# A change to a kernel

A Trainium2 kernel in Tile for eight cores. Each change is traced through the code before it is run; then its result is given, and at the end why.

## The inputs

From the reference program:

~~~python
D_MODEL = 1024
BATCH = 1
SEQ = 256
DEPTH = 2
GRID_W = 64
CTX_LEN = 256
HEAD_DIM = 64
ATTN_WIDTH = D_MODEL // 2
N_Q_HEADS = ATTN_WIDTH // HEAD_DIM
N_KV_HEADS = 2
Q_GROUP = N_Q_HEADS // N_KV_HEADS
KV_WIDTH = N_KV_HEADS * HEAD_DIM
ATTN_SCALE = HEAD_DIM ** -0.5
Q_BLOCK = 128
ROPE_THETA = 10000.0
POOL_WINDOWS = (2, 4, 8, 16)
POOL_WIDTH = D_MODEL - ATTN_WIDTH
POOL_GROUP_DIM = POOL_WIDTH // len(POOL_WINDOWS)
IN_A_WIDTH = ATTN_WIDTH + 2 * KV_WIDTH + POOL_WIDTH
OUT_A_WIDTH = ATTN_WIDTH + POOL_WIDTH
CHUNK = 128
GMLP_WIDTH = D_MODEL
GMLP_GROUPS = 8
GMLP_GROUP_DIM = GMLP_WIDTH // GMLP_GROUPS
D_FF = 2816
N_MOD = 9
EPS = 1e-6
N_EVEN = (DEPTH + 1) // 2
N_ODD = DEPTH // 2
kernel_name = "hybrid_attn_pool_gmlp_dit_trunk"
_drawn_inputs = setup_float32
def setup_float32(seed: int = 0) -> dict:
    key = jax.random.key(0)
    ks = jax.random.split(key, 20)
    f32 = jnp.float32
    def nrm(k, shape, fan_in):
        return jax.random.normal(k, shape, f32) * (fan_in ** -0.5)
    def gain(k, shape):
        return 1.0 + 0.05 * jax.random.normal(k, shape, f32)
    return {
        "x": jax.random.normal(ks[0], (BATCH, SEQ, D_MODEL), f32),
        "c": jax.random.normal(ks[1], (BATCH, D_MODEL), f32),
        "ctx": jax.random.normal(ks[2], (BATCH, CTX_LEN, D_MODEL), f32),
        "c_ctx": jax.random.normal(ks[3], (D_MODEL,), f32),
        "w_mod": 0.5 * nrm(ks[4], (DEPTH, D_MODEL, N_MOD * D_MODEL), D_MODEL),
        "b_mod": 0.01 * jax.random.normal(ks[5], (DEPTH, N_MOD * D_MODEL), f32),
        "norm_g": gain(ks[6], (DEPTH, 3, D_MODEL)),
        "ffn_w13": nrm(ks[7], (DEPTH, 2, D_MODEL, 2 * D_FF), D_MODEL),
        "ffn_w2": nrm(ks[8], (DEPTH, 2, D_FF, D_MODEL), D_FF),
        "w_in_a": nrm(ks[9], (N_EVEN, D_MODEL, IN_A_WIDTH), D_MODEL),
        "qk_norm_g": gain(ks[10], (N_EVEN, 2, HEAD_DIM)),
        "pool_w": nrm(ks[11], (N_EVEN, len(POOL_WINDOWS), POOL_GROUP_DIM, POOL_GROUP_DIM), POOL_GROUP_DIM),
        "pool_scale": gain(ks[12], (N_EVEN, POOL_WIDTH)),
        "w_out_a": nrm(ks[13], (N_EVEN, OUT_A_WIDTH, D_MODEL), OUT_A_WIDTH),
        "w_in_c": nrm(ks[14], (N_ODD, D_MODEL, 2 * GMLP_WIDTH), D_MODEL),
        "v_norm_g": gain(ks[15], (N_ODD, GMLP_WIDTH)),
        "w_sp": nrm(ks[16], (N_ODD, GMLP_GROUPS, CHUNK, CHUNK), CHUNK),
        "b_sp": gain(ks[17], (N_ODD, GMLP_GROUPS, CHUNK)),
        "w_out_c": nrm(ks[18], (N_ODD, GMLP_WIDTH, D_MODEL), GMLP_WIDTH),
    }
def setup_float32(seed=0):
    import zlib
    import numpy as np
    out = dict(_drawn_inputs(seed))
    spreads = {}
    factors = {'ctx': 5.028,
     'b_mod': 3.738,
     'qk_norm_g': 8.0,
     'pool_scale': 5.628,
     'v_norm_g': 5.251,
     'b_sp': 5.528}
    for name, (base, spread) in spreads.items():
        noise = np.random.default_rng([zlib.crc32(name.encode()), seed]).standard_normal(out[name].shape)
        drawn = base * np.exp(spread * noise) if base else spread * noise
        out[name] = __import__('jax').numpy.asarray(drawn.astype(out[name].dtype))
    for name, factor in factors.items():
        out[name] = (out[name] * factor).astype(out[name].dtype)
    return out
def setup_inputs():
    return {k: jnp.asarray(v).astype(jnp.bfloat16) for k, v in setup_float32(0).items()}
~~~

## The kernel

This version passes the check below. Parts that the changes do not touch are left out, as marked.

~~~python
import numpy as np
import ml_dtypes
from concourse import mybir, bass
from concourse.libnrt import PhysicalAddress, get_dma_mask_from_physical, logical_to_physical_core_id
BF = mybir.dt.bfloat16
F32 = mybir.dt.float32
AX = ("core_a", "core_b", "hbm")
ACT = mybir.ActivationFunctionType
ALU = mybir.AluOpType
XAX = mybir.AxisListType.X
EPS = 1e-6
D = 1024
# ... lines 13 to 27 left out
def _tables():
    half, grid = 32, 64
    inv = 10000.0 ** (-np.arange(0, half, 2, dtype=np.float32) / half)
# ... lines 31 to 60 left out
class Kern:
    def __init__(self, tc, ins, out):
        self.tc, self.nc, self.ins, self.out = tc, tc.nc, ins, out
        self.dmaq = self.nc.sync
    def xchg(self, src_of, dst, me_of):
        tc, nc, cc = self.tc, self.nc, self.cc
        sem = self.sems.pop(0)
# ... lines 68 to 85 left out
    def mod_xchg(self, i):
        tc, nc, cc = self.tc, self.nc, self.cc
        sem = self.sems.pop(0)
# ... lines 89 to 123 left out
    def build(self):
        tc, nc = self.tc, self.nc
        with tc.sbuf_pool(name="w", bufs=1) as self.wp, tc.sbuf_pool(name="s", bufs=1) as self.sb, \
                tc.psum_pool(name="ps", bufs=2) as self.ps:
            sb = self.sb
            stages = ["f0", "at", "f1", "f2", "gm", "f3"]
            self.ag, self.agb, self.st, self.sts = {}, {}, {}, {}
            AGS = [("f0", b) for b in ("C0", "C1", "X0", "X1")] + [("at", b) for b in ("C0", "C1", "X0", "X1")]
            AGS += [(s, b) for s in ("f1", "f2", "gm", "f3") for b in ("X0", "X1")]
            shared = []
            home = {("f1", "X0"): ("f0", "C0"), ("f1", "X1"): ("f0", "C1"), ("f2", "X0"): ("f0", "X0"), ("f2", "X1"): ("f0", "X1"),
                    ("gm", "X0"): ("at", "C0"), ("gm", "X1"): ("at", "C1"), ("f3", "X0"): ("at", "X0"), ("f3", "X1"): ("at", "X1")}
            for s, b in AGS:
# ... lines 137 to 142 left out
                if s != "f0":
                    self.st[s, b] = sb.tile([128, 8, 1], F32, name=f"st_{s}{b}")
                    self.sts[s, b] = sb.tile([128, 1], F32, name=f"sts_{s}{b}")
                    shared.append(self.st[s, b][:])
            self.st0 = sb.tile([128, 8, 4], F32, name="st0")
            self.recs = [sb.tile([128, 8, 128], BF, name=f"rec{i}") for i in range(4)]
            self.parts = [sb.tile([128, 8, 128], BF, name=f"part{i}") for i in range(4)]
            self.vst = {b: sb.tile([128, 8, 1], F32, name=f"vst{b}") for b in ("X0", "X1")}
            self.fin_t = {b: self.recs[2 + t] for t, b in enumerate(("X0", "X1"))}
# ... lines 152 to 157 left out
            with tc.collective(replica_groups=[list(range(8))], shared_outs=shared, sems=56) as cc:
                self.cc = cc
                self.sems = list(cc.sems)
                self.lsem = self.sems.pop()
# ... lines 162 to 171 left out
    def psm(self, shape, dt=F32, tag="m", name=None):
        return self.ps.tile(shape, dt, tag=tag, name=name or "psm", bufs=2 if tag in ("psD", "m") else 1)
    def loads(self):
        nc, sb, ins = self.nc, self.sb, self.ins
        self.depth, self.flight = 0, []
        self.late_fn = None
# ... lines 178 to 216 left out
        self.w13, self.w2 = {}, {}
# ... lines 218 to 231 left out
        def l2(i, f):
            if (i, f) == (1, 1):
                t = self.w2[0, 0]
# ... lines 235 to 237 left out
            self.w2[i, f] = t
# ... lines 239 to 262 left out
        self.wA = self.wp.tile([128, 8, 320], BF, name="wA")
# ... lines 264 to 266 left out
        q.dma_start(out=self.wA[:, :, 64:128], in_=wa[:, :, bass.ds(hkv * 64 + 512, 64)])
        q.dma_start(out=self.wA[:, :, 128:192], in_=wa[:, :, bass.ds(hkv * 64 + 640, 64)])
        q.dma_start(out=self.wA[:, :, 0:64], in_=wa[:, :, bass.ds(pid * 64, 64)])
        for k in (0, 4):
            q.dma_start(out=self.wA[:, k:k + 4, 192:320], in_=wa[:, k:k + 4, bass.ds(g * 128 + 768, 128)])
# ... lines 272 to 278 left out
        self.woA = self.wp.tile([128, D], BF, name="woA")
        for h in range(2):
            q.dma_start(out=self.woA[0:64, h * 512:(h + 1) * 512], in_=ins["w_out_a"][0][bass.ds(pid * 64, 64), bass.ds(cols[h], 512)])
            q.dma_start(out=self.woA[64:128, h * 512:(h + 1) * 512], in_=ins["w_out_a"][0][bass.ds(pid * 64 + 512, 64), bass.ds(cols[h], 512)])
# ... lines 283 to 297 left out
        self.woC = self.wp.tile([128, D], BF, name="woC")
        for h in range(2):
            q.dma_start(out=self.woC[:, h * 512:(h + 1) * 512], in_=ins["w_out_c"][0][:, bass.ds(cols[h], 512)])
        self.late = lambda: (l13(1, 1), l2(1, 1))
    def mods(self, i, js):
        nc = self.nc
        for j in js:
            p = self.psm([128, 2], name="pmod")
# ... lines 306 to 309 left out
            nc.vector.tensor_scalar(m[:], p[:], self.vT[:, i * 9 + j:i * 9 + j + 1], None, ALU.add)
    def modc(self, i, p=None, ts=None):
        nc = self.nc
        n = MG[i][2]
        p = p or self.psm([128, n, 2], name="pmodc")
# ... lines 315 to 322 left out
                self.nc.tensor.matmul(p[:, t, :], lhsT=self.wmc[i][:, k, t * 128:(t + 1) * 128], rhs=self.sc[:, :, k], start=k == 0 and t == 0, stop=k == 7 and t == n - 1)
    def modc_send(self, i, p):
        (self.nc.vector.tensor_copy if i == 2 else self.nc.scalar.copy)(out=self.msrc[i][:], in_=p[:])
        self.mod_xchg(i)
    def modc_fin(self, i):
        nc = self.nc
        L, j0, n = MG[i]
        m = self.sb.tile([128, n, 2], F32, name=f"mod_{i}")
        nc.vector.tensor_tensor(m[:], self.mdst[i][:], self.vT[:, L * 9 + j0:L * 9 + j0 + n].unsqueeze(2).broadcast_to([128, n, 2]), ALU.add)
        for t in range(n):
            self.m[L, j0 + t] = m[:, t, :]
        for nn in ((1,), (2,), (0, 1, 2))[i]:
            self.mkG(L, nn)
    def mkG(self, i, n):
        js, jh = 3 * n + 1, 3 * n
        g = self.sb.tile([128, 2], F32, name=f"G{i}{n}")
        self.nc.vector.tensor_scalar(g[:], self.m[i, js], 1.0, self.vT[:, 18 + i * 3 + n:19 + i * 3 + n], ALU.add, ALU.mult)
        self.G[i, n] = g
    def mkgate(self, i, j, half, ws=(0,)):
        for w in ws:
            t = self.sb.tile([128, 128], BF, name=f"dg{i}{j}{w}")
            self.nc.gpsimd.tensor_scalar(t[:], self.idb[:], self.m[i, j][:, w:w + 1], 0.5 if half else 1.0, ALU.mult, ALU.mult)
            self.gate[i, j, w] = t
    def shiftcol(self, s, blk, i, n):
        w = 1 if blk[0] == "C" else 0
        self.nc.gpsimd.tensor_copy(out=self.agb[s, blk][:, 128:129], in_=self.m[i, 3 * n][:, w:w + 1])
    def stat(self, s, blk):
        nc = self.nc
        p = self.psm([128, 1], name="pst")
        nc.tensor.matmul(p[:], lhsT=self.sq[s, blk][:], rhs=self.oneb[:], start=True, stop=True)
        nc.vector.tensor_scalar(self.sts[s, blk][:], p[:], EPS / 8, None, ALU.add)
        self.gather(self.sts[s, blk], self.st[s, blk])
    def rstd_of(self, s, blk, now=True):
        ss = self.ss[s, blk] = self.sb.tile([128, 1], F32, tag="ss", bufs=3, name="ss")
        self.nc.vector.tensor_reduce(ss[:], self.st[s, blk][:].rearrange("p a b -> p (a b)"), XAX, ALU.add)
        if now:
            self.rstd_pow(s, blk)
    def rstd_pow(self, s, blk):
        r = self.sb.tile([128, 1], F32, name=f"rstd_{s}{blk}")
        self.nc.gpsimd.tensor_tensor(r[:], self.ss[s, blk][:], self.mhalf[:, 0:1], ALU.pow)
        self.rstd[s, blk] = r
    def rowb(self, s, blk):
        nc = self.nc
        p = self.psm([128, 128], name="prb")
        nc.tensor.matmul(p[:], lhsT=self.rstd[s, blk][:].broadcast_to([128, 128]), rhs=self.idf[:], start=True, stop=True)
        rb = self.sb.tile([128, 128], F32, tag="rb", bufs=5, name="rb")
        nc.scalar.copy(out=rb[:], in_=p[:])
        self.rb[s, blk] = rb[:]
    def table(self, func):
        self.nc.scalar.activation(self.dmy[:, 1:2], self.dmy[:, 0:1], func)
    def up_mm(self, s, blk, i, f, which, ms=(0, 1, 2)):
        nc = self.nc
        h = self.ag[s, blk]
        w = self.w13[i, f]
        off = 0 if which == "A" else DFF
        for m in ms:
            tag = f"ps{which}" + ("2" if m == 2 else "")
            key = (s, blk, tag)
            if key not in self.upps:
                self.upps[key] = self.psm([128, 1 if m == 2 else 2, 130], tag=tag, name=tag)
            p = self.upps[key]
            for k in range(8):
                c = k * 704 + off + m * 128
                nc.tensor.matmul(p[:, m % 2, 0:129], lhsT=w[:, c:c + 128], rhs=h[:, k, 0:129], start=k == 0, stop=k == 7)
    def evA(self, s, blk):
        nc, sb = self.nc, self.sb
        rb = self.rb[s, blk].unsqueeze(1)
        ta = sb.tile([128, 3, 128], F32, tag="ta", bufs=2, name="ta")
        s1 = sb.tile([128, 3, 128], BF, tag="s1", bufs=2, name="s1")
        sab = sb.tile([128, 3], F32, tag="sab", bufs=2, name="sab")
        for a, b in ((0, 2), (2, 3)):
            pa = self.upps[s, blk, ("psA", "psA2")[a // 2]]
            nc.vector.tensor_copy(out=sab[:, a:b], in_=pa[:, :, 128])
            nc.vector.tensor_tensor(ta[:, a:b], pa[:, :, 0:128], rb.broadcast_to([128, b - a, 128]), ALU.mult)
            for m in range(a, b):
                nc.scalar.activation(s1[:, m, :], ta[:, m, :], ACT.Silu, bias=sab[:, m:m + 1])
        self.s1[s, blk] = s1
# ... lines 400 to 407 stand in the diff
                self.rowb(s, blk)
            self.up_mm(s, blk, i, f, "A", (2,))
            self.evA(s, blk)
# ... lines 411 to 423 stand in the diff
        if mid:
            mid()
# ... lines 426 to 432 stand in the diff
        part = self.parts[self.nrs % 4]
# ... lines 434 to 450 stand in the diff
        self.rec[s, blk] = rec
# ... lines 452 to 469 stand in the diff
        p = self.psm([128, 128], tag=tag, name="py")
        for n, t in enumerate(self.xs[blk]):
            nc.tensor.matmul(p[:], lhsT=self.idb[:], rhs=t, start=n == 0, stop=False)
        rec = self.rec[s, blk]
        for r in range(8):
            nc.tensor.matmul(p[:], lhsT=self.gate[i, j, w][:], rhs=rec[:, r, :], start=False, stop=r == 7)
        self.yp[blk] = p
    def ag_send(self, blk, ns, i, n):
        w = 1 if blk[0] == "C" else 0
        a = self.agb[ns, blk]
        self.nc.scalar.activation(a[:, 0:128], self.yp[blk][:], ACT.Copy, scale=self.G[i, n][:, w:w + 1])
        self.gather(a, self.ag[ns, blk])
        sq = self.sb.tile([128, 128], BF, tag="sq", bufs=3, name="sq")
        self.nc.scalar.activation(sq[:], self.yp[blk][:], ACT.Square)
        self.sq[ns, blk] = sq
    def resid(self, blk):
        nc = self.nc
        t = self.sb.tile([128, 2, 128], BF, tag=f"xs{blk}", bufs=2, name=f"xs{blk}")
        nc.vector.tensor_copy(out=t[:, 0, :], in_=self.yp[blk][:])
        nc.vector.tensor_tensor(t[:, 1, :], self.yp[blk][:], t[:, 0, :], ALU.subtract)
        self.xs[blk] = (t[:, 0, :], t[:, 1, :])
    def fin(self, s, blk, i, j, ns, gi, gn):
# ... lines 492 to 506 stand in the diff
            self.nc.tensor.matmul(p[:], lhsT=self.idb[:], rhs=self.idb[:], start=True, stop=True)
# ... lines 508 to 514 stand in the diff
        self.loads()
        self.oneb = sb.tile([128, 1], BF, name="oneb")
        nc.vector.memset(self.oneb[:], 1.0 / D)
        self.mhalf = sb.tile([128, 4], F32, name="mhalf")
        nc.vector.memset(self.mhalf[:], -0.5)
        for b, a in self.agb.items():
            nc.gpsimd.memset(a[:, 129:130], 0.0)
        self.dmy = sb.tile([128, 2], F32, name="dmy")
        nc.vector.memset(self.dmy[:], 0.5)
        self.table(ACT.Silu)
        self.sc = sb.tile([128, 2, 8], BF, name="sc")
        nc.scalar.activation(self.sc[:], self.craw[:], ACT.Silu)
        pv = self.psm([128, 32], BF, name="pv")
        self.sq0 = sb.tile([128, 4, 128], BF, name="sq0")
        for t, blk in enumerate(B4):
            p = self.psm([128, 128], BF, tag="psD", name="pxt")
            nc.tensor.transpose(p[:], self.xr[:, t, :], self.idb[:])
            x = sb.tile([128, 128], BF, name=f"x0{blk}")
            nc.vector.tensor_copy(out=x[:], in_=p[:])
            self.xs[blk] = (x[:],)
            nc.scalar.activation(self.sq0[:, t], x[:], ACT.Square)
        self.act_loads()
        nc.tensor.transpose(pv[:], self.vrow[:], self.idb[0:32, 0:32])
        self.vT = sb.tile([128, 32], F32, name="vT")
        nc.vector.tensor_copy(out=self.vT[:], in_=pv[:])
        self.mods(0, (1, 0))
        self.mkG(0, 0)
        for blk in B4:
            self.shiftcol("f0", blk, 0, 0)
        pst = self.psm([128, 4], name="pst0")
        for t in range(4):
            nc.tensor.matmul(pst[:, t:t + 1], lhsT=self.sq0[:, t], rhs=self.oneb[:], start=True, stop=True)
        def send0(blk):
            w = 1 if blk[0] == "C" else 0
            a = self.agb["f0", blk]
            nc.vector.tensor_scalar(a[:, 0:128], self.xs[blk][0], self.G[0, 0][:, w:w + 1], None, ALU.mult)
            self.gather(a, self.ag["f0", blk])
        self.warm(24)
        send0("X0")
        ss = sb.tile([128, 4], F32, name="ss0s")
        nc.vector.tensor_scalar(ss[:], pst[:], EPS / 8, None, ALU.add)
        self.gather(ss, self.st0)
        send0("X1")
        s4 = sb.tile([128, 4], F32, name="s4")
        nc.vector.tensor_reduce(s4[:], self.st0[:].rearrange("p r t -> p t r"), XAX, ALU.add)
        r4 = sb.tile([128, 4], F32, name="r4")
        nc.gpsimd.tensor_tensor(r4[:], s4[:], self.mhalf[:, 0:4], ALU.pow)
        for t, blk in enumerate(B4):
            self.rstd["f0", blk] = r4[:, t:t + 1]
        send0("C0")
        send0("C1")
        self.attn_prep()
        up = lambda s, b, i, f, h=(None, None): self.ffn_up(s, b, i, f, *h)
        up("f0", "X0", 0, 0)
        self.rowb("f0", "X1")
        self.up_mm("f0", "X1", 0, 0, "A")
        self.evA("f0", "X1")
        self.down("f0", "X0", 0, 0)
        for b in B4[2:]:
            self.rowb("f0", b)
        up("f0", "X1", 0, 0)
        self.modc_send(0, self.modc(0))
        self.up_mm("f0", "C0", 0, 0, "A")
        self.modc_fin(0)
        self.evA("f0", "C0")
        self.mkgate(0, 2, True, (0, 1))
        for b in B4:
            self.shiftcol("at", b, 0, 1)
        up("f0", "C0", 0, 0, self.fin("f0", "X0", 0, 2, "at", 0, 1))
        self.shsend(0)
        self.down("f0", "X1", 0, 0, lambda: self.rstd_of("at", "X0"))
# ... lines 586 to 599 stand in the diff
        mid()
        self.proj_sq("X1")
        self.proj_rope("X1")
# ... lines 603 to 609 stand in the diff
        self.proj_pool()
        self.projT("X0")
        self.projV("X0")
        self.projB("X1")
        self.kv_mm("C0", "psB2")
        self.kv_ctx("C0", False)
        p1 = self.modc(1)
        self.projT("X1", False)
        self.projP("X0")
        self.projP("X1")
        self.rstd_of("at", "C1")
        self.kv_p("C0")
        self.projT2("X1")
        self.kv_mm("C1", "psA2")
        self.kv_ctx("C1")
        self.kvB("C0")
        self.kvT("C0", "m")
        self.attend_a()
        self.kv_v("C0")
        self.kvB("C1")
        self.kvT("C1", "m")
        self.projV("X1")
        self.kv_v("C1")
        self.modc_send(1, p1)
        pv2 = self.psm([128, 32], BF, tag="psD", name="pv2")
        nc.tensor.transpose(pv2[:], self.vrow2[:], self.idb[0:32, 0:32])
        self.vT2 = sb.tile([128, 32], F32, name="vT2")
        self.attend(pv2)
        self.modc_fin(1)
        self.mkgate(0, 5, False)
        for b in ("X0", "X1"):
            self.shiftcol("f1", b, 0, 2)
        self.late()
        self.warm(14)
        p2 = self.psm([128, 9, 2], tag="psB", name="pmodc")
        self.modc_k(2, p2, range(0, 6))
# ... lines 646 to 652 stand in the diff
        self.modc_k(2, p2, range(6, 8))
# ... lines 654 to 660 stand in the diff
        def ffn(s, i, f, prev, gi, gn, gj, nxt, fill):
            up(s, "X0", i, f, self.fin(prev[0], "X1", prev[1], prev[2], s, gi, gn) if prev else (None, None))
            self.down(s, "X0", i, f, (lambda: self.rstd_of(s, "X1")) if prev else None)
            fill()
            if nxt:
                up(s, "X1", i, f, self.fin(s, "X0", i, gj, *nxt))
                if nxt[0] == "gm":
                    self.table(GELU)
                self.down(s, "X1", i, f, lambda: self.rstd_of(nxt[0], "X0"))
            else:
                up(s, "X1", i, f)
        def fill():
            self.modc_fin(2)
            self.mkgate(0, 8, True)
            self.shsend(1)
            for b in ("X0", "X1"):
                self.shiftcol("f2", b, 1, 0)
        ffn("f1", 0, 1, None, 0, 2, 8, ("f2", 1, 0), fill)
        def fill():
# ... lines 680 to 687 stand in the diff
        self.gm_vn("X0")
        mid, late = self.fin("f2", "X1", 1, 2, "gm", 1, 1)
        self.warm(8)
# ... lines 691 to 697 stand in the diff
        for b in ("X0", "X1"):
            self.shiftcol("f3", b, 1, 2)
        self.gm_in("X1")
        self.gm_u("X1")
        self.gm_v("X1")
        self.gm_vn("X1")
        self.warm(16)
        mid, late = self.fin("gm", "X0", 1, 5, "f3", 1, 2)
# ... lines 706 to 716 stand in the diff
            rec = self.rec["f3", b]
            for n, x in enumerate(self.xs[b]):
                nc.tensor.matmul(p[:], lhsT=x, rhs=self.idb[:], start=n == 0, stop=False)
            for r in range(8):
                nc.tensor.matmul(p[:], lhsT=rec[:, r, :], rhs=self.gate[1, 8, 0][:], start=False, stop=r == 7)
            o = sb.tile([128, 128], BF, name=f"o{b}")
            nc.vector.tensor_copy(out=o[:], in_=p[:])
            self.gather(o, self.fin_t[b])
            nc.sync.dma_start(out=self.out[0, t * 128:(t + 1) * 128, :], in_=self.fin_t[b][:].rearrange("p r f -> p (r f)"))
        last("X0", 0)
        self.down("f3", "X1", 1, 1)
        last("X1", 1)
    def attn_prep(self):
        nc, sb = self.nc, self.sb
        self.Ct = sb.tile([128, 2, 2, 64], F32, name="Ct")
        self.St = sb.tile([128, 2, 2, 64], F32, name="St")
        for b in range(2):
            cb = self.cs[:, b, 0, :].unsqueeze(1).broadcast_to([128, 2, 64])
            nc.gpsimd.tensor_tensor(self.Ct[:, b], cb, self.qkg[:], ALU.mult)
            for a in range(2):
                sv = self.St[:, b, a].rearrange("p (h y e) -> p h y e", h=2, y=2)
                cv = self.cs[:, b, 1, :].rearrange("p (h y e) -> p h y e", h=2, y=2)
                gv = self.qkg[:, a].rearrange("p (h y e) -> p h y e", h=2, y=2)
                for y in range(2):
                    nc.gpsimd.tensor_tensor(sv[:, :, y], cv[:, :, y], gv[:, :, 1 - y], ALU.mult)
        self.kT = sb.tile([128, 512], BF, name="kT")
        self.V = sb.tile([128, 4, 128], BF, name="V")
        nc.gpsimd.memset(self.V[:, :, 64:128], 0.0)
        self.pp = sb.tile([128, 2, 128], BF, name="pp")
        self.ri, self.rr = {}, {}
        self.onesb = sb.tile([128, 64], BF, name="onesb")
        nc.gpsimd.memset(self.onesb[:], 1.0)
        for b in ("X0", "X1"):
            self.ri[b] = sb.tile([128, 128], BF, name=f"ri{b}")
            nc.gpsimd.memset(self.ri[b][:, 64:128], 1.0)
            self.rr[b] = sb.tile([128, 128], F32, name=f"rr{b}")
        self.zz, self.zt = {}, {}
        for b in ("C0", "C1", "X0", "X1"):
            self.zz[b] = sb.tile([128, 2, 128], BF, name=f"zz{b}")
            nc.gpsimd.memset(self.zz[b][:], 0.0)
            self.zt[b] = sb.tile([128, 2, 65], F32, name=f"zt{b}")
            nc.gpsimd.memset(self.zt[b][:, :, 64:65], 8 * EPS ** 0.5)
        self.swb, self.kvz = {}, {}
        self.qT, self.pz = {}, {}
    def shsend(self, i):
        t = self.sb.tile([128, 2], BF, name=f"shs{i}")
        self.nc.gpsimd.tensor_copy(out=t[:], in_=self.m[i, 3])
        self.gather(t, self.sh[i])
    def shiftW(self, i, w, wt, c0, c1, name, tag):
        nc = self.nc
        p = self.psm([128, c1 - c0], tag=tag, name="psw")
        for k in range(8):
            nc.tensor.matmul(p[:], lhsT=self.sh[i][:, k, w:w + 1].broadcast_to([128, 128]), rhs=wt[:, k, c0:c1], start=k == 0, stop=k == 7)
        t = self.sb.tile([128, c1 - c0], F32, name=name)
        nc.scalar.copy(out=t[:], in_=p[:])
        return t
    def proj_mm(self, blk, s, w, c0, c1, tag="psA"):
        nc = self.nc
        h = self.ag[s, blk]
        p = self.psm([128, c1 - c0], tag=tag, name="pproj")
        for k in range(8):
            nc.tensor.matmul(p[:], lhsT=h[:, k, 0:128], rhs=w[:, k, c0:c1], start=k == 0, stop=k == 7)
        return p
    def kv_mm(self, blk, tag):
        self.pz[blk] = self.proj_mm(blk, "at", self.wA, 64, 192, tag)
    def kv_v(self, blk):
        sw = self.swb["C"]
        self.nc.vector.scalar_tensor_tensor(
            self.V[:, self.slot[blk], 0:64], self.pz[blk][:, 64:128], self.rstd["at", blk][:], sw[:, 64:128], ALU.mult, ALU.add)
    def kv_p(self, blk):
        rk, ss = self.kvz[blk][1], self.kvz[blk][2]
        self.nc.gpsimd.tensor_tensor(rk[:], ss[:], self.mhalf[:, 0:1], ALU.pow)
    def kv_ctx(self, blk, p_now=True):
        nc, sb = self.nc, self.sb
        t = self.slot[blk]
        sw = self.swb["C"]
        p = self.pz[blk]
        r = self.rstd["at", blk][:]
        z = self.zt[blk]
        nc.vector.scalar_tensor_tensor(z[:, 0, 0:64], p[:, 0:64], r, sw[:, 0:64], ALU.mult, ALU.add)
        sqk = sb.tile([128, 65], F32, tag="sqk", bufs=2, name="sqk")
        ss = sb.tile([128, 1], F32, tag="ssk", bufs=2, name="ssk")
        nc.scalar.activation(sqk[:], z[:, 0], ACT.Square, scale=0.125, accum_out=ss[:])
        rk = sb.tile([128, 1], F32, tag="rk", bufs=2, name="rk")
        self.kvz[blk] = (z, rk, ss)
        if p_now:
            self.kv_p(blk)
    def kvB(self, blk):
        nc, sb = self.nc, self.sb
        z, rk, _ = self.kvz[blk]
        nc.vector.scalar_tensor_tensor(self.zz[blk][:, 1, 0:64], z[:, 0, 0:64], rk[:], self.qkg[:, 1, :], ALU.mult, ALU.mult)
    def kvT(self, blk, tag):
        nc = self.nc
        t = self.slot[blk]
        pt = self.psm([128, 128], BF, tag=tag, name="pkt")
        nc.tensor.transpose(pt[:], self.zz[blk][:, 1, :], self.idb[:])
        nc.scalar.copy(out=self.kT[:, t * 128:(t + 1) * 128], in_=pt[:])
    def proj_qkv(self, blk):
        self.pz[blk] = self.proj_mm(blk, "at", self.wA, 0, 192, "psD")
    def proj_pool(self):
        nc = self.nc
        p = self.ppool = self.psm([128, 2, 128], tag="psA", name="ppool")
        for t, b in enumerate(("X0", "X1")):
            for k in range(8):
                nc.tensor.matmul(p[:, t, :], lhsT=self.ag["at", b][:, k, 0:128], rhs=self.wA[:, k, 192:320], start=k == 0, stop=k == 7)
    def proj_p(self, blk):
        self.nc.gpsimd.tensor_tensor(self.kvz[blk][1][:], self.kvz[blk][2][:], self.mhalf[:, 0:2], ALU.pow)
    def proj_z(self, blk, sq=True):
        nc, sb = self.nc, self.sb
        t = int(blk[1])
        sw = self.swb["X"]
        p = self.pz[blk]
        r = self.rstd["at", blk][:]
        zt = self.zt[blk]
        z = zt[:, :, 0:64]
        nc.vector.scalar_tensor_tensor(z, p[:, 0:128].rearrange("p (a d) -> p a d", a=2), r, sw[:, 0:128].rearrange("p (a d) -> p a d", a=2), ALU.mult, ALU.add)
# ... lines 833 to 835 left out
    def proj_sq(self, blk):
        nc, sb = self.nc, self.sb
        zt = self.zt[blk]
        ss = sb.tile([128, 2], F32, tag="ssx", bufs=2, name="ssx")
        sqk = sb.tile([128, 2, 65], F32, tag="sqx", bufs=2, name="sqx")
        for a in range(2):
            nc.scalar.activation(sqk[:, a], zt[:, a], ACT.Square, scale=0.125, accum_out=ss[:, a:a + 1])
        rk = sb.tile([128, 2], F32, tag="rkx", bufs=2, name="rkx")
        self.kvz[blk][1:] = [rk, ss]
    def proj_rope(self, blk):
        nc, sb = self.nc, self.sb
        t = int(blk[1])
        z = self.kvz[blk][0]
        tmp = sb.tile([128, 2, 64], F32, tag="ropet", bufs=2, name="ropet")
        zc = sb.tile([128, 2, 64], F32, tag="ropec", bufs=2, name="ropec")
        v = lambda ap: ap.rearrange("p a (h y e) -> p a h y e", h=2, y=2)
        tv, zv, sv = v(tmp[:]), v(z), v(self.St[:, t])
        for y in range(2):
            nc.vector.tensor_tensor(tv[:, :, :, y], zv[:, :, :, 1 - y], sv[:, :, :, y], ALU.mult)
        nc.vector.tensor_tensor(zc[:], z, self.Ct[:, t], ALU.mult)
        nc.vector.tensor_tensor(zc[:], zc[:], tmp[:], ALU.add)
        self.kvz[blk][0] = zc
    def projV(self, blk):
        nc = self.nc
        t = int(blk[1])
        p, r, sw = self.pz[blk], self.rstd["at", blk][:], self.swb["X"]
        nc.vector.scalar_tensor_tensor(self.V[:, t, 0:64], p[:, 128:192], r, sw[:, 128:192], ALU.mult, ALU.add)
    def projP(self, blk):
        t = int(blk[1])
        self.nc.scalar.activation(self.pp[:, t, :], self.ppool[:, t, :], ACT.Copy, scale=self.rstd["at", blk][:])
    def projB(self, blk):
        nc, sb = self.nc, self.sb
        zc, rk, _ = self.kvz[blk]
        for a in (1, 0):
            nc.vector.tensor_scalar(self.zz[blk][:, a, 0:64], zc[:, a], rk[:, a:a + 1], (0.125, 1.0)[a], ALU.mult, ALU.mult)
    def projT(self, blk, now=True):
        nc, sb = self.nc, self.sb
        t = int(blk[1])
        qT = sb.tile([128, 128], BF, name=f"qT{blk}")
        self.qT[blk] = qT
        pt = self.psm([128, 2, 128], BF, name="pqt")
        for a in (1, 0):
            nc.tensor.transpose(pt[:, a], self.zz[blk][:, a, :], self.idb[:])
        self.pqt = pt
        if now:
            self.projT2(blk)
    def projT2(self, blk):
        t = int(blk[1])
        cp = self.nc.vector.tensor_copy
        cp(out=self.kT[:, t * 128:(t + 1) * 128], in_=self.pqt[:, 1])
        cp(out=self.qT[blk][:], in_=self.pqt[:, 0])
    def attend_a(self):
        nc, sb = self.nc, self.sb
        self.P = {}
        for b in ("X0", "X1"):
            p = self.P[b] = self.psm([128, 512], tag=("psB", "psA")[int(b[1])], name="psc")
            nc.tensor.matmul(p[:, 0:384], lhsT=self.qT[b][:], rhs=self.kT[:, 0:384], start=True, stop=True)
    def attend(self, pv2):
        nc, sb = self.nc, self.sb
        BX = ("X0", "X1")
        P, E, PTs, CAT, sm = self.P, {}, {}, {}, {}
        for b in BX:
            nc.tensor.matmul(P[b][:, 384:512], lhsT=self.qT[b][:], rhs=self.kT[:, 384:512], start=True, stop=True)
            nm = sb.tile([128, 1], F32, tag="nm", bufs=2, name="nm")
            nc.vector.tensor_reduce(nm[:], P[b][:], XAX, ALU.max, negate=True)
            e = E[b] = sb.tile([128, 512], BF, tag="e", bufs=2, name="e")
            sm[b] = sb.tile([128, 1], F32, tag="sm", bufs=2, name="sm")
            nc.scalar.activation(e[:], P[b][:], ACT.Exp, bias=nm[:], scale=1.0, accum_out=sm[b][:])
        pd = self.psm([128, 256], tag="psD", name="ppd")
        for t in range(2):
            nc.tensor.matmul(pd[:], lhsT=self.pp[:, t, :], rhs=self.band[:, t, :], start=t == 0, stop=t == 1)
        self.dT = sb.tile([128, 256], BF, name="dT")
        nc.vector.tensor_copy(out=self.dT[:], in_=pd[:])
        self.warm(4)
        nc.vector.tensor_copy(out=self.vT2[:], in_=pv2[:])
        for b in BX:
            PT = PTs[b] = sb.tile([128, 4, 128], BF, tag="PT", bufs=2, name="PT")
            pts = []
            for hf in range(2):
                pt = self.psm([128, 2, 128], tag="psD", name="ppt") if b == "X0" else self.psm([128, 2, 128], tag=("psB2", "m")[hf], name="ppt")
                pts.append(pt)
                for c in range(2):
                    cc = hf * 2 + c
                    nc.tensor.matmul(pt[:, c, :], lhsT=E[b][:, cc * 128:(cc + 1) * 128], rhs=self.idb[:], start=True, stop=True)
            ri = sb.tile([128, 1], F32, tag="ri", bufs=2, name="ri")
            nc.vector.reciprocal(ri[:], sm[b][:])
            nc.vector.tensor_scalar(self.ri[b][:, 0:64], self.onesb[:], ri[:], None, ALU.mult)
            nc.vector.tensor_copy(out=PT[:, 0:2, :], in_=pts[0][:])
            nc.scalar.copy(out=PT[:, 2:4, :], in_=pts[1][:])
        for b in BX:
            t = int(b[1])
            prr = self.psm([128, 128], tag=("psA2", "psA")[int(b[1])], name="prr")
            nc.tensor.matmul(prr[:], lhsT=self.ri[b][:], rhs=self.idb[:], start=True, stop=True)
            nc.scalar.copy(out=self.rr[b][:], in_=prr[:])
            pc = self.psm([128, 128], name="pcat")
            nc.tensor.matmul(pc[:], lhsT=self.pw[:], rhs=self.dT[:, t * 128:(t + 1) * 128], start=True, stop=False)
            for c in range(4):
                nc.tensor.matmul(pc[:], lhsT=self.V[:, c, :], rhs=PTs[b][:, c, :], start=False, stop=c == 3)
            cat = CAT[b] = sb.tile([128, 128], BF, tag="cat", bufs=2, name="cat")
# ... lines 935 to 942 stand in the diff
        nc.tensor.transpose(p[:], self.wsp[:], self.idb[:])
        self.wspT = sb.tile([128, 128], BF, name="wspT")
        nc.scalar.copy(out=self.wspT[:], in_=p[:])
        self.swv = self.shiftW(1, 0, self.wC, 128, 256, "swv", "m")
        self.u, self.v, self.vsum, self.vn, self.us, self.vt = {}, {}, {}, {}, {}, {}
        for b in ("X0", "X1"):
            self.vt[b] = sb.tile([128, 129], F32, name=f"vt{b}")
            nc.gpsimd.memset(self.vt[b][:, 128:129], 32 * (EPS / 8) ** 0.5)
    def gm_in(self, blk):
        nc, sb = self.nc, self.sb
        h = self.ag["gm", blk]
        pv = self.proj_mm(blk, "gm", self.wC, 128, 256, tag="psA")
        tv = sb.tile([128, 128], F32, tag="gtv", bufs=2, name="gtv")
        nc.vector.scalar_tensor_tensor(tv[:], pv[:], self.rstd["gm", blk][:], self.swv[:], ALU.mult, ALU.add)
        v = self.vt[blk]
        nc.scalar.activation(v[:, 0:128], tv[:], GELU)
        sq = sb.tile([128, 129], F32, tag="gsq", bufs=2, name="gsq")
        vs = sb.tile([128, 1], F32, tag="gvs", bufs=2, name="gvs")
        nc.scalar.activation(sq[:], v[:], ACT.Square, scale=1.0 / 32, accum_out=vs[:])
        self.v[blk], self.vsum[blk] = v, vs
    def gm_u(self, blk):
        nc, sb = self.nc, self.sb
        h = self.ag["gm", blk]
        pu = self.psm([128, 130], tag="psB", name="pu")
        for k in range(8):
            nc.tensor.matmul(pu[:, 0:129], lhsT=self.wC[:, k, 0:128], rhs=h[:, k, 0:129], start=k == 0, stop=k == 7)
        self.rowb("gm", blk)
        su = sb.tile([128, 1], F32, tag="gsu", bufs=2, name="gsu")
        nc.vector.tensor_copy(out=su[:], in_=pu[:, 128:129])
        tu = sb.tile([128, 128], F32, tag="gtu", bufs=2, name="gtu")
        nc.vector.tensor_tensor(tu[:], pu[:, 0:128], self.rb["gm", blk], ALU.mult)
        u = sb.tile([128, 128], F32, tag="gu", bufs=2, name="gu")
        nc.scalar.activation(u[:], tu[:], GELU, bias=su[:])
        self.u[blk] = u
    def gm_v(self, blk):
        self.gather(self.vsum[blk], self.vst[blk])
    def gm_vn(self, blk):
        nc, sb = self.nc, self.sb
        ss = sb.tile([128, 1], F32, tag="gss", bufs=2, name="gss")
        nc.vector.tensor_reduce(ss[:], self.vst[blk][:].rearrange("p a b -> p (a b)"), XAX, ALU.add)
        rv = sb.tile([128, 1], F32, tag="grv", bufs=2, name="grv")
        nc.gpsimd.tensor_tensor(rv[:], ss[:], self.mhalf[:, 0:1], ALU.pow)
        vn = sb.tile([128, 128], BF, tag="gvn", bufs=2, name="gvn")
        nc.vector.tensor_scalar(vn[:], self.v[blk][:, 0:128], rv[:], None, ALU.mult)
        self.vn[blk] = vn
    def gm_sp(self, blk):
        nc, sb = self.nc, self.sb
        p = self.psm([128, 128], name="psv")
        nc.tensor.matmul(p[:], lhsT=self.vn[blk][:], rhs=self.wspT[:], start=True, stop=True)
        sv = sb.tile([128, 128], F32, tag="gsv", bufs=2, name="gsv")
        nc.vector.scalar_tensor_tensor(sv[:], p[:], self.vT2[:, 0:1], self.bsp[:], ALU.mult, ALU.add)
        us = sb.tile([128, 128], BF, tag="gus", bufs=2, name="gus")
        nc.vector.tensor_tensor(us[:], sv[:], self.u[blk][:], ALU.mult)
# ... lines 996 to 1002 stand in the diff
~~~

## The check

Each version is built for the chip and then run in the instruction-level simulator with its race detector on. The run must end, and the outputs must be finite and agree with the reference within bounds. A version can fail by a data race, a semaphore race, a deadlock, NaN or inf, wrong values, a read of memory that it has not written, or a refusal by the build. The simulator fills memory that was never written with NaN and refuses most reads of bytes that still belong to an earlier tile. Tile gives a tile its slot at its first write; tiles of one tag take their slots in the order in which the code first writes them, while other ready work may be reordered; a deadlock over slots is found when the kernel is built.

## Change 1, to the kernel above

~~~diff
--- before.py
+++ after.py
@@ -400,8 +400,11 @@
     def ffn_up(self, s, blk, i, f, mid=None, late=None):
         nc, sb = self.nc, self.sb
         if self.late_fn:
-            self.late_fn()
+            for g in self.late_fn:
+                g()
             self.late_fn = None
+        for key in list(self.last_hid):
+            self.last_hid.pop(key)()
         if (s, blk) not in self.s1:
             self.up_mm(s, blk, i, f, "A", (0, 1))
             if (s, blk) not in self.rb:
@@ -411,13 +414,13 @@
         self.up_mm(s, blk, i, f, "B", (0, 1))
         rb = self.rb[s, blk]
         s1 = self.s1[s, blk]
-        hid = self.hid[s, blk] = sb.tile([128, 3, 128], BF, tag="hid", bufs=3, name="hid")
+        hid = self.hid[s, blk] = [sb.tile([128, n, 128], BF, tag=f"hid{n}", bufs=3, name="hid") for n in (2, 1)]
         tb = sb.tile([128, 3, 128], F32, tag="tb", bufs=2, name="tb")
         pb = self.upps[s, blk, "psB"]
         def sc(a, b, p):
             nc.vector.tensor_tensor(tb[:, a:b], p[:, :, 0:128], rb.unsqueeze(1).broadcast_to([128, b - a, 128]), ALU.mult)
         def st(m, p):
-            nc.vector.scalar_tensor_tensor(hid[:, m, :], tb[:, m, :], p[:, m % 2, 128:129], s1[:, m, :], ALU.add, ALU.mult)
+            nc.vector.scalar_tensor_tensor(hid[m // 2][:, m % 2, :], tb[:, m, :], p[:, m % 2, 128:129], s1[:, m, :], ALU.add, ALU.mult)
         sc(0, 2, pb)
         st(0, pb)
         st(1, pb)
@@ -426,7 +429,7 @@
         self.up_mm(s, blk, i, f, "B", (2,))
         pb2 = self.upps[s, blk, "psB2"]
         sc(2, 3, pb2)
-        st(2, pb2)
+        self.last_hid[s, blk] = lambda: st(2, pb2)
         self.late_fn = late
     def out_ev(self, s, blk, mm, after=None):
         nc = self.nc
@@ -434,17 +437,19 @@
         rec = self.recs[self.nrs % 4]
         self.nrs += 1
         sem = self.sems.pop(0)
-        tags = {("f0", "C1"): ("psA", "psA2"), ("at", "X1"): ("psB", "psB2")}.get((s, blk), ("psD", "psD"))
-        ps = [self.psm([128, 4, 128], tag=t, name="psD") for t in tags]
+        tags = {("f0", "C1"): ("psA", "psA2", "psB"), ("at", "X1"): ("psB", "psB2")}.get((s, blk), ("psD", "psD", "psA2") if s in ("f1", "f2", "f3") else ("psD", "psD"))
+        split = len(tags) == 3
+        ms = (range(4), range(4, 6), range(6, 8)) if split else (range(4), range(4, 8))
+        ps = [(self.psm([128, len(m), 128], tag=t, name="psD"), m) for t, m in zip(tags, ms)]
         if len(mm) > 1:
             mm[0](ps)
         for half in range(2):
-            p = ps[half]
-            mm[-1](p, half * 4)
-            if (s in ("at", "gm") and half == 0) or ((s, blk) == ("f0", "C0") and half == 1):
-                nc.vector.tensor_copy(out=part[:, half * 4:half * 4 + 4, :], in_=p[:])
-            else:
-                nc.scalar.copy(out=part[:, half * 4:half * 4 + 4, :], in_=p[:])
+            grp = ps[1:] if half else ps[:1]
+            for p, m in grp:
+                mm[-1](p, m)
+            for n, (p, m) in enumerate(grp):
+                dve = n == 0 if split and half else (s in ("at", "gm") and half == 0) or ((s, blk) == ("f0", "C0") and half == 1)
+                (nc.vector.tensor_copy if dve else nc.scalar.copy)(out=part[:, m[0]:m[-1] + 1, :], in_=p[:])
             self.a2a_half(part, rec, sem, half == 0)
             if half == 0 and after:
                 after()
@@ -452,18 +457,22 @@
     def down(self, s, blk, i, f, after=None):
         nc = self.nc
         hid, w2 = self.hid[s, blk], self.w2[i, f]
-        def one(p, m0, k):
-            for m in range(4):
-                c = (m0 + m) * 128
-                nc.tensor.matmul(p[:, m, :], lhsT=w2[:, k, c:c + 128], rhs=hid[:, k, :], start=k == 0 and m == 0, stop=k == 2 and m == 3)
+        def one(p, ms, k):
+            for m in ms:
+                nc.tensor.matmul(p[:, m - ms[0], :], lhsT=w2[:, k, m * 128:(m + 1) * 128], rhs=hid[k // 2][:, k % 2, :], start=k == 0 and m == ms[0], stop=k == 2 and m == ms[-1])
         def first(ps):
-            for half in range(2):
+            one(*ps[0], 0)
+            late, self.late_fn = self.late_fn, None
+            if late:
+                late[0]()
+            self.last_hid.pop((s, blk), lambda: None)()
+            one(*ps[0], 1)
+            if late:
+                late[1]()
+            for p in ps[1:]:
                 for k in range(2):
-                    one(ps[half], half * 4, k)
-                if half == 0 and self.late_fn:
-                    self.late_fn()
-                    self.late_fn = None
-        self.out_ev(s, blk, (first, lambda p, m0: one(p, m0, 2)), after)
+                    one(*p, k)
+        self.out_ev(s, blk, (first, lambda p, m: one(p, m, 2)), after)
     def red(self, s, blk, i, j, ns, tag="m"):
         nc = self.nc
         w = 1 if blk[0] == "C" else 0
@@ -492,15 +501,12 @@
         def mid():
             self.red(s, blk, i, j, ns)
             self.ag_send(blk, ns, gi, gn)
-        def late():
+        def late0():
             self.stat(ns, blk)
+        def late1():
             if blk[0] == "X":
                 self.resid(blk)
-        return mid, late
-    def fin_now(self, *a):
-        mid, late = self.fin(*a)
-        mid()
-        late()
+        return mid, (late0, late1)
     def warm(self, n, tag="m"):
         p = self.psm([128, 128], tag=tag, name="pwarm")
         for _ in range(n):
@@ -508,7 +514,7 @@
     def body(self):
         nc, sb, tc = self.nc, self.sb, self.tc
         self.m, self.G, self.gate, self.xs, self.xG = {}, {}, {}, {}, {}
-        self.ss = {}
+        self.ss, self.last_hid = {}, {}
         self.rstd, self.rb, self.upps, self.hid, self.rec, self.sq, self.s1, self.yp = {}, {}, {}, {}, {}, {}, {}, {}
         B4 = ("X0", "X1", "C0", "C1")
         self.slot = {b: t for t, b in enumerate(B4)}
@@ -586,14 +592,14 @@
         up("f0", "C1", 0, 0, self.fin("f0", "X1", 0, 2, "at", 0, 1))
         self.down("f0", "C0", 0, 0)
         self.down("f0", "C1", 0, 0, lambda: self.rstd_of("at", "X1"))
-        self.swb["X"] = self.shiftW(0, 0, self.wA, 0, 192, "swbX", "psB")
+        self.swb["X"] = self.shiftW(0, 0, self.wA, 0, 192, "swbX", "psB2")
         self.proj_qkv("X0")
         mid, late = self.fin("f0", "C0", 0, 2, "at", 0, 1)
         mid()
         self.proj_z("X0")
         self.proj_rope("X0")
         self.proj_qkv("X1")
-        late()
+        [g() for g in late]
         self.proj_p("X0")
         self.proj_z("X1", False)
         mid, late = self.fin("f0", "C1", 0, 2, "at", 0, 1)
@@ -603,7 +609,7 @@
         self.swb["C"] = self.shiftW(0, 1, self.wA, 64, 192, "swbC", "psB")
         self.table(ACT.Exp)
         self.warm(3)
-        late()
+        [g() for g in late]
         self.proj_p("X1")
         self.projB("X0")
         self.rstd_of("at", "C0")
@@ -646,7 +652,7 @@
         mid, late = self.fin("at", "X0", 0, 5, "f1", 0, 2)
         mid()
         self.warm(6, "psA2")
-        late()
+        [g() for g in late]
         self.red("at", "X1", 0, 5, "f1", "psD")
         self.ag_send("X1", "f1", 0, 2)
         self.table(ACT.Silu)
@@ -654,7 +660,7 @@
         self.stat("f1", "X1")
         self.rstd_of("f1", "X0", False)
         self.resid("X1")
-        self.warm(16, "psA2")
+        self.warm(11, "psA2")
         self.modc_send(2, p2)
         self.rstd_pow("f1", "X0")
         self.rstd_of("f1", "X1")
@@ -680,8 +686,8 @@
             self.mkgate(1, 2, True)
             for b in ("X0", "X1"):
                 self.shiftcol("gm", b, 1, 1)
-            self.gm_prep()
         ffn("f2", 1, 0, ("f1", 0, 8), 1, 0, 2, ("gm", 1, 1), fill)
+        self.gm_prep()
         self.gm_in("X0")
         self.gm_u("X0")
         self.gm_v("X0")
@@ -691,7 +697,7 @@
         mid()
         self.warm(6)
         self.gm_sp("X0")
-        late()
+        [g() for g in late]
         self.gm_out("X0")
         self.rstd_of("gm", "X1")
         self.mkgate(1, 5, False)
@@ -706,11 +712,11 @@
         mid()
         self.warm(6)
         self.gm_sp("X1")
-        late()
+        [g() for g in late]
         self.gm_out("X1", lambda: self.rstd_of("f3", "X0"))
         self.table(ACT.Silu)
         self.mkgate(1, 8, True)
-        self.warm(16)
+        self.warm(4)
         ffn("f3", 1, 1, ("gm", 1, 5), 1, 2, 8, None, lambda: None)
         def last(b, t):
             p = self.psm([128, 128], name="py")
@@ -935,8 +941,8 @@
             nc.vector.scalar_tensor_tensor(cat[:], pc[:], self.vT2[:, 1:2], self.rr[b][:], ALU.mult, ALU.mult)
         for b in BX:
             cat = CAT[b]
-            self.out_ev("at", b, (lambda p, m0: [nc.tensor.matmul(
-                p[:, m, :], lhsT=self.woA[:, (m0 + m) * 128:(m0 + m + 1) * 128], rhs=cat[:], start=True, stop=True) for m in range(4)],))
+            self.out_ev("at", b, (lambda p, ms: [nc.tensor.matmul(
+                p[:, m - ms[0], :], lhsT=self.woA[:, m * 128:(m + 1) * 128], rhs=cat[:], start=True, stop=True) for m in ms],))
     def gm_prep(self):
         nc, sb = self.nc, self.sb
         p = self.psm([128, 128], BF, name="pwsp")
@@ -996,7 +1002,7 @@
         self.us[blk] = us
     def gm_out(self, blk, after=None):
         nc = self.nc
-        self.out_ev("gm", blk, (lambda p, m0: [nc.tensor.matmul(
-            p[:, m, :], lhsT=self.woC[:, (m0 + m) * 128:(m0 + m + 1) * 128], rhs=self.us[blk][:], start=True, stop=True) for m in range(4)],), after)
+        self.out_ev("gm", blk, (lambda p, ms: [nc.tensor.matmul(
+            p[:, m - ms[0], :], lhsT=self.woC[:, m * 128:(m + 1) * 128], rhs=self.us[blk][:], start=True, stop=True) for m in ms],), after)
 def kernel(tc, ins, outs):
     Kern(tc, ins, outs[0]).build()
~~~

### Trace

1. The hunks, in order.
- `ffn_up` head: `late_fn` becomes a tuple that is looped over; a new dict `last_hid` is flushed.
- `ffn_up` body: `hid` is split into tags `hid2` [128,2,128] and `hid1` [128,1,128], bufs=3 each; `st(2, pb2)` is deferred into `last_hid[s, blk]`.
- `out_ev`: two or three PSUM tiles, ranges 0-3, 4-5, 6-7; tags psA/psA2/psB for ("f0","C1"), psD/psD/psA2 for f1, f2, f3; evacuation engine choice changed.
- `down`: `one(p, ms, k)`, a new order in `first`.
- `fin`: late split into `late0`, `late1`; `fin_now` removed.
- `body`: `last_hid` created; swbX moves from psB to psB2; `late()` calls become loops; warm counts change; `gm_prep` moves after the f2 `ffn`.
- attention and gmlp `out_ev` lambdas take a range.

2. Banks. `psm` gives psD and m two buffers and psA, psA2, psB, psB2 one: 2+2+4 = 8 banks. No tag is added. The largest tile, [128,4,128] fp32, is 2048 bytes, and a two-block tile is 1024 bytes. The total stays at 8 banks. In SBUF, `hid` was 768 bytes times 3; now (512+256) times 3, the same.

3. Indices of `hid`. Writes are `hid[m // 2][:, m % 2, :]`: m=0 and 1 go to tile 0, m=2 goes to tile 1 slot 0. Reads are `hid[k // 2][:, k % 2, :]`, the same map. The scalar `p[:, m % 2, 128:129]` for m=2 is psB2 index 0 in a [128,1,130] tile. In bounds.

4. Is every deferred `st` traced before the k=2 matmul that reads it? For f0 X0: up, then down X0, where `first` pops (f0,X0) before `one(*ps[0], 1)`; k=2 comes later in `mm[-1]`. For f0 X1: up X1 defers, and up C0 flushes at its head before down X1. C0 is flushed by up C1, before down C0. C1 is popped in down C1. In `ffn`, each X0 is popped by its own down; f3 X1 is pending across `last("X0", 0)` and popped by the down after it. `pop(..., lambda: None)` covers those already flushed. None is missing.

5. Does a deferred read hold a slot that something earlier in the code needs? It holds psB2, tb (2 buffers) and s1 (2). The next psB2 writer after up X1 is in up C0, after the flush. `evA("f0","C0")` runs while X1 is pending: s1 of X0 is already released by down X0, X1 holds one, C0 takes the other. During up C1, C0 has been flushed. A new tb comes only inside `ffn_up`, after the flush. hid2 at up C1: X1 has gone through its down, leaving C0 and C1. swbX on psB2 is written after down C1, where its `st` was popped. No cycle over slots.

6. New PSUM tags in `out_ev`. For f0 C1, psA and psA2 were last read by `evA`, psB by `st(0, pb)` and `st(1, pb)`, all earlier in code and not dependent on down. After it, swbC takes psB once the ACT copy has drained the third tile. In f1, f2 and f3, psA2 was read by that block's `evA`; the following block's `up_mm` A comes only after this down, because `ffn` does not prefetch A. The `warm(11, "psA2")` tile precedes f1 and has no reader. For at X1, psB and psB2 remain two tags, and p2 takes psB after `attend`. No wait loops back.

7. Accumulation flags. For ms=range(4,6): k=0, m=4 has start, which clears its bank's bits; m=5 finds them clear and overwrites, as the Trainium skill's PSUM page describes for disjoint columns. k=1 and k=2 add. Range(6,8) lies in another bank, with its own start at m=6. Range(4) sees k=0, then a `stat` matmul into an m bank, then k=1: another bank, so its bits survive. Stop falls at k=2, m=ms[-1]. For at and gm every block has start and stop with one matmul, so a later start loses no partial sum.

8. Evacuation. `part[:, m[0]:m[-1] + 1, :]` gives 0:4, 4:6, 6:8, matching tile lengths; on two-tag calls 0:4, 4:8. For split second halves n=0 goes to DVE and n=1 to ACT, reading different banks. Each reads fp32 PSUM and writes bf16 SBUF, legal on both. `a2a_half` is left out; it receives the same `part` and half flag after both copies are traced, so the dependencies on both writers are recorded through the tile. For f0 C0, half 1, `dve` is true as before.

9. Late functions. `up` passes `*h`, so late is a tuple or None. In down, `late[0]` is `stat`, reading `sq`, set by `ag_send` in mid; `late[1]` is `resid`, reading `yp`. Tag m: py holds one buffer until `resid`, pst takes the second. `rowb` in `ffn_up` precedes `mid()`. Two suffice. `rstd_of` as `after` runs at half 0, after `first` has traced `stat`, so `st` has its gather. Every explicit `late()` site (C0, C1, at X0, f2 X1, gm X0) became a loop. No printed call of `fin_now` remains.

10. Semaphores. `out_ev` still pops its own before `first`, and `stat` pops afterwards; the number of gathers is unchanged, and each core traces one order. `gm_prep` has no gather, so moving it shifts no pop.

11. `gm_prep` position. It makes wspT, swv, `vt` and the dicts. First readers are `gm_in` (`swv`, `vt`) and `gm_sp`; both follow. Between the old and new place only the f2 ffn runs, which reads none of them. Its input `sh[1]` is sent by `shsend(1)` in the f1 fill. Its two m tiles come after `resid` has freed py.

12. Could earlier sends or fewer warm matmuls break reuse of rec across cores? With 4 recs, at X0 (number 4) reuses rec0 of f0 X0. A sender needs gathered `at` data from every core, which follows each core's `red` of f0 X0. f2 X0 (8) likewise follows f1, which needs `red` of at X0; f3 X0 (12) follows `red` of f2 X0. `fin_t` is recs 2 and 3, last filled by gm X0 and X1 (10, 11), whose `red` precedes the f3 gathers that the final outputs need. The chain is by data, not by warm time.

13. Instruction order. PE: k=0, stat, k=1, then k=2 waiting on DVE `st`, itself behind the `stat` add, which needs only the earlier stat matmul. That chain is acyclic.

14. Weighing. Nothing found fails. The riskiest new access is the deferred read of psB2 and write of `hid1`; it is closed by the flush at the head of `ffn_up` and by `self.last_hid.pop((s, blk), lambda: None)()` before k=2. Next is psA2 as a third output bank, closed by `evA` preceding it and the next A matmuls following it. The left-out exchange code is the remaining doubt. The forecast is a pass.

Verdict before the run: it passes the check (chance of passing: 88 in 100).

### Result

The version passed the check.

## Why change 1 passed

A near version deadlocked:

~~~text
concourse.bass_interp.DeadlockException: Deadlock detected!
Tile psB2_1924 (needed by I-1925, InstMatmult from kernel.py::386) is waiting for a slot of tag 'psB2' (without tag= or offset=, a tile's tag is its name) of pool 'ps' (bufs=1); all of that tag's slots are held by psB2_1544.
If the tiles on a line above must be live at the same time, raise bufs= for their tag or give some of them another tag.
Core 0, ins I-1926, InstMatmult from kernel.py::386 deadlocked waiting for instruction I-1925, InstMatmult from kernel.py::386 to start in instruction I-1926
[cut]
~~~

From that version to this one:

~~~diff
--- before.py
+++ after.py
@@ -404,4 +404,6 @@
                 g()
             self.late_fn = None
+        for key in list(self.last_hid):
+            self.last_hid.pop(key)()
         if (s, blk) not in self.s1:
             self.up_mm(s, blk, i, f, "A", (0, 1))
@@ -464,5 +466,5 @@
             if late:
                 late[0]()
-            self.last_hid.pop((s, blk))()
+            self.last_hid.pop((s, blk), lambda: None)()
             one(*ps[0], 1)
             if late:
~~~

The easiest break was the deferred read `self.last_hid[s, blk] = lambda: st(2, pb2)`, because tag psB2 has one buffer. `up("f0", "X1", 0, 0)` leaves that read pending, and `up("f0", "C0", 0, 0, ...)` is traced before `self.down("f0", "X1", 0, 0, ...)`. The flush at the head of `ffn_up`, `self.last_hid.pop(key)()`, traces X1's `st` before C0's `self.up_mm(s, blk, i, f, "B", (2,))` needs the slot.

The near version lacks that loop. Its message says psB2_1924, needed by matmul I-1925, waits for the one slot held by psB2_1544. The message does not name the blocks. Likely 1544 is f0 X1's tile and 1924 is C0's, since X0's read is popped by its own `down` before X1's psB2 tile is written. X1's last reader then comes later in the code than the tile that needs its slot, and I-1926 waits behind I-1925.

The deciding rule is the message's own, together with the order: all slots of psB2 are held, the next tile must wait, and the read that would free the slot is itself queued behind work that needs that tile. A tile's slot is released only after all of that tile's accessors. Once the flush exists, `pop((s, blk), lambda: None)` is needed too, because X1 and C0 in f0 are already popped when their `down` runs; without the default that pop would raise a KeyError (not run).

On a chip. No chip run of this version is shown, and a pass in the simulator leaves that open.

The trace in hindsight. The forecast was right, and by the real cause. Step 5 decided it: it named psB2's next writer after up X1 and closed it with the flush. Step 4 covered the same flush and the `lambda: None` default. The pass settles the slot-cycle question of steps 5, 6 and 9 for the checker.

The recounts agree: 8 banks, 512+256 bytes per `hid` pair, and rec numbers 0 to 13, with 10 and 11 on recs 2 and 3.

Steps 8, 10 and 12 leaned on left-out code: `a2a_half`, `gather` and the exchange. Step 12 worked out only rec0 and the `fin_t` recs.

To carry over. When a change defers the last read of a PSUM tile whose tag has one buffer, find the next tile of that tag in code order and check that the deferred read is traced before it. Where two places may flush the read, check that the second tolerates an empty entry.
